# Two-layer modulated trunk: bidirectional gated recurrence, differential attention, gMLP

A Trainium2 kernel in Tile, and a series of changes to it. Each change is traced through the code, then its result is given.

The kernel keeps 768 tokens feature-major in 16 residual tiles, normalises and modulates them in `h_tile`, and splits each result into a high and a low `F32R` part so that three matmuls stand for one fp32 product. `run_layer` walks a list of projection jobs: the first four accumulate while `h_tile` produces their inputs, the rest run one after another, and each job's handler evacuates PSUM with ScalarE, VectorE or both. Unit results go to DRAM scratch or stay in `Q3` tiles, after which 16 output projections add them to the residual. PSUM is fully assigned: two `pp` slots of two banks each and four `a1` slots of one bank each. Tile orders engines and DMAs by tracked accesses, and rotating tags such as `K3`, `Q3` and `T3` hand a slot on only after its last reader.

## The inputs

The reference program's inputs, by name, type and shape:

~~~text
x: float32 [1, 512, 2048]
c: float32 [1, 2048]
ctx: float32 [1, 256, 2048]
c_ctx: float32 [2048]
ada_w: float32 [2, 2048, 6144]
ada_b: float32 [2, 6144]
norm_w: float32 [2, 2048]
w_in: float32 [2, 2048, 8192]
gmlp_ln_w: float32 [2, 512]
gmlp_ln_b: float32 [2, 512]
gmlp_ws: float32 [2, 4, 128, 128]
gmlp_bs: float32 [2, 4, 128]
hgrn_lower_bounds: float32 [2, 2, 512]
hgrn_norm_w: float32 [2, 128]
diff_lambda: float32 [2, 4, 128]
diff_subln_w: float32 [2, 256]
w_out: float32 [2, 2048, 2048]
final_norm_w: float32 [2048]
~~~

## The kernel

This version passes the check below.

~~~python
import math
from contextlib import ExitStack
import numpy as np
import concourse.bass as bass
import concourse.tile as tile
from concourse import mybir
from concourse.masks import make_identity
from concourse._compat import with_exitstack
F32 = mybir.dt.float32
F32R = mybir.dt.float32r
U8 = mybir.dt.uint8
BF16 = mybir.dt.bfloat16
AF = mybir.ActivationFunctionType
ALU = mybir.AluOpType
AX = mybir.AxisListType
PSUM = bass.MemoryType.PSUM
DRAM = bass.MemoryType.DRAM
P = 128
D = 2048
KT = D // P
LAT = 512
CTX = 256
T = LAT + CTX
NCH = T // P
NLAT = LAT // P
DEPTH = 2
EPS = 1e-6
SCALE = 128 ** -0.5
LEVELS = 7
FWD = (4, 5, 0, 1, 2, 3)
BWD = (5, 4, 3, 2, 1, 0)
COL = dict(au=0, av=4, az=8, bq=12, bi=16, bff=20, bfb=24, bz=28, cq=32, ck=40, cv=48, cz=56)
def view(t, offset, dims):
    return bass.AP(t.tensor, t.offset + offset, [list(t.ap[0])] + [list(d) for d in dims])
@with_exitstack
def trunk(
    ctx: ExitStack,
    tc: tile.TileContext,
    xT, cc, ada_w, ada_b, norm_w, w_in, w_out, ln_w, ln_b, ws, bs, lbs,
    hnorm, dlam, subln, fnorm, rope, masks, sel, out,
):
    nc = tc.nc
    V, S, G, PE, SP = nc.vector, nc.scalar, nc.gpsimd, nc.tensor, nc.sync
    cp = ctx.enter_context(tc.tile_pool(name="cp", bufs=1))
    ap = ctx.enter_context(tc.tile_pool(name="ap", bufs=1))
    wp = ctx.enter_context(tc.tile_pool(name="wp", bufs=1))
    gp = ctx.enter_context(tc.tile_pool(name="gp", bufs=1))
    sp = ctx.enter_context(tc.tile_pool(name="sp", bufs=3))
    ps = ctx.enter_context(tc.tile_pool(name="ps", bufs=1, space=PSUM))
    dp = ctx.enter_context(tc.tile_pool(name="dp", bufs=1, space=DRAM))
    uid = [0]
    def nm(s):
        uid[0] += 1
        return f"{s}_{uid[0]}"
    BUFS = dict(A6=2, B6=2, C6=2, K3=4, Q3=4, T3=4, WT=2)
    def g6(tag, dt=F32, shape=(P, 2, T)):
        return gp.tile(list(shape), dt, tag=tag, bufs=BUFS[tag], name=nm(tag))
    def g3(tag, dt=F32, shape=(P, T)):
        return gp.tile(list(shape), dt, tag=tag, bufs=BUFS[tag], name=nm(tag))
    def small(tag, shape, dt=F32, bufs=3):
        return sp.tile(list(shape), dt, tag=tag, bufs=bufs, name=nm(tag))
    def p_main(shape=(P, T)):
        return ps.tile(list(shape), F32, tag="pp", bufs=2, name=nm("pp"))
    def p_one(shape):
        return ps.tile(list(shape), F32, tag="a1", bufs=4, name=nm("a1"))
    def chunk_banks(n):
        return [(c, min(c + 4, n), p_one([P, 4, P])) for c in range(0, n, 4)]
    def const(name, shape, dt=F32):
        return cp.tile(list(shape), dt, tag=name, name=name)
    def load_const(name, src, shape, dt=F32, eng=None):
        t = const(name, shape, dt)
        (eng or S).dma_start(t, src)
        return t
    ident = const("ident", [P, P])
    make_identity(nc, ident)
    fold = const("fold", [P, 32])
    V.tensor_reduce(fold, view(ident, 0, [[1, 32], [32, 4]]), axis=AX.X, op=ALU.add)
    ones = const("ones", [P, P])
    G.memset(ones, 1.0)
    mean_col = const("mean_col", [P, 1])
    G.memset(mean_col, 1.0 / D)
    mhalf = const("mhalf", [P, 8])
    G.memset(mhalf, -0.5)
    cc_s = load_const("cc_s", cc, [P, KT, 2], eng=SP)
    sel_s = load_const("sel_s", sel, [P, 2])
    sg_c = g3("T3", shape=(P, KT, 2))
    S.activation(sg_c, cc_s, AF.Sigmoid)
    V.tensor_tensor(cc_s, cc_s, sg_c, op=ALU.mult)
    sc = g3("T3", shape=(P, KT, 32))
    G.memset(sc, 0.0)
    V.tensor_copy(sc[:, :, 0:2], cc_s)
    def broadcast6(t2d, n):
        return view(t2d, 0, [[0, n], [1, P]])
    xslots = []
    def xslot_reset():
        xslots.clear()
    def xslot(i):
        if 8 <= i < 12:
            return g3("Q3")
        if i % 2 == 0:
            xslots.append(g6("A6" if i < 4 else "B6" if i < 8 else "C6"))
        return xslots[-1][:, i % 2, :]
    def square_into(acc, src, n, first, eng):
        if first:
            S.activation(acc[:, :n], src[:, :n], AF.Square)
            return
        sq = g3("T3")
        S.activation(sq[:, :n], src[:, :n], AF.Square)
        eng.tensor_tensor(acc[:, :n], acc[:, :n], sq[:, :n], op=ALU.add)
    def rstd_broadcast(acc, n):
        nt = n // P
        pm = p_one([P, 8])
        for j in range(nt):
            PE.matmul(pm[:, j : j + 1], acc[:, j * P : (j + 1) * P], mean_col, start=True, stop=True)
        ms = small("ms", [P, 8], bufs=1)
        V.tensor_scalar(ms[:, :nt], pm[:, :nt], EPS, None, op0=ALU.add)
        rs = small("rs", [P, 8], bufs=1)
        G.tensor_tensor(rs[:, :nt], ms[:, :nt], mhalf[:, :nt], op=ALU.pow)
        dg = g3("T3", shape=(P, NCH, P))
        V.tensor_tensor(
            dg[:, :nt, :], broadcast6(ident, nt), view(rs, 0, [[1, nt], [0, P]]), op=ALU.mult
        )
        dgf = dg.rearrange("p a b -> p (a b)")
        rb = g3("WT")
        for lo in range(0, n, 512):
            hi = min(lo + 512, n)
            pb = p_one([P, 512])
            PE.matmul(pb[:, : hi - lo], ones, dgf[:, lo:hi], start=True, stop=True)
            S.copy(rb[:, lo:hi], pb[:, : hi - lo])
        return rb
    adaT = [const(f"adaT{l}", [P, 48, 2]) for l in range(DEPTH)]
    gmul = [const(f"gmul{l}", [P, KT, 2]) for l in range(DEPTH)]
    adab_s, normw_s = [], []
    for l in range(DEPTH):
        adab_s.append(load_const(f"adab{l}", ada_b[l], [P, 48]))
        normw_s.append(load_const(f"normw{l}", norm_w[l], [P, KT]))
    def ada_finish(l, n0, nn, pt):
        V.tensor_tensor(
            adaT[l][:, n0 : n0 + nn, :], pt, view(adab_s[l], n0, [[1, nn], [0, 2]]), op=ALU.add
        )
        if KT <= n0 < 2 * KT:
            k0 = n0 - KT
            V.scalar_tensor_tensor(
                gmul[l][:, k0 : k0 + nn, :],
                adaT[l][:, n0 : n0 + nn, :],
                1.0,
                view(normw_s[l], k0, [[1, nn], [0, 2]]),
                op0=ALU.add,
                op1=ALU.mult,
            )
    def ada_src(l, kt, n, c0, w):
        return ada_w[l, kt * P : (kt + n) * P, c0 : c0 + w].rearrange("(k p) n -> p k n", p=P)
    def ada_pe(l, n0):
        pa = p_one([P, 260])
        kt = 0
        while kt < KT:
            nk = min(3, KT - kt)
            wt = g3("K3", shape=(P, 3, 256))
            SP.dma_start(wt[:, :nk, :], ada_src(l, kt, nk, n0 * P, 256))
            for k in range(nk):
                j = (kt + k) % 4
                PE.matmul(
                    pa[32 * j : 32 * j + 32, :256],
                    sc[:, kt + k, :],
                    wt[:, k, :],
                    start=(kt + k < 4),
                    stop=(kt + k >= KT - 4),
                    tile_position=(0, 32 * j),
                )
            kt += nk
        sb = g3("T3", shape=(P, 256))
        V.tensor_copy(sb, pa[:, :256])
        pt = pa[:, 256:260].rearrange("p (n i) -> p n i", i=2)
        for n in range(2):
            PE.matmul(pt[:, n, :], sb[:, n * P : (n + 1) * P], sel_s, start=True, stop=True)
        ada_finish(l, n0, 2, pt)
    def ada_dve(l, nb):
        acc = gp.tile([P, 2, 256], F32, tag="acc", bufs=1, name=nm("acc"))
        for kt in range(KT):
            if kt % 2 == 0:
                wt = wp.tile([P, 2, 256], F32, tag="adas", bufs=2, name=nm("adas"))
                SP.dma_start(wt, ada_src(l, kt, 2, nb * 256, 256))
            for i in range(2):
                sca = cc_s[:, kt, i : i + 1]
                if kt == 0:
                    V.tensor_scalar(acc[:, i, :], wt[:, 0, :], sca, None, op0=ALU.mult)
                else:
                    V.scalar_tensor_tensor(
                        acc[:, i, :], wt[:, kt % 2, :], sca, acc[:, i, :], op0=ALU.mult, op1=ALU.add
                    )
            yield
        tr = g3("T3", shape=(P, 16, 32))
        V.transpose(tr.rearrange("p a b -> p (a b)"), acc.rearrange("p a b -> p (a b)"))
        red = small("red", [P, 16], bufs=2)
        V.tensor_reduce(red, tr, axis=AX.X, op=ALU.add)
        pt = p_one([P, 2, 2])
        for q in range(4):
            PE.matmul(
                pt[32 * q : 32 * q + 32, :, :],
                fold,
                view(red, q, [[4, 2], [8, 2]]),
                start=True,
                stop=True,
                tile_position=(0, 32 * q),
            )
        ada_finish(l, 2 * nb, 2, pt)
    def act_tiles(i):
        hi = ap.tile([P, T], F32R, tag=f"hi{i}", bufs=1, name=nm(f"hi{i}"))
        lo = ap.tile([P, T], F32R, tag=f"lo{i}", bufs=1, name=nm(f"lo{i}"))
        return hi, lo
    def h_tile(l, kt, x, rb):
        hi, lo = act_tiles(kt)
        t = g3("T3")
        for i, (a, b) in enumerate(((0, LAT), (LAT, T))):
            shift = adaT[l][:, kt, i : i + 1]
            V.scalar_tensor_tensor(
                t[:, a:b], x[:, a:b], gmul[l][:, kt, i : i + 1], rb[:, a:b], op0=ALU.mult, op1=ALU.mult
            )
            S.activation(hi[:, a:b], t[:, a:b], AF.Identity, bias=shift)
            V.scalar_tensor_tensor(
                lo[:, a:b], t[:, a:b], shift, hi[:, a:b].bitcast(F32), op0=ALU.add, op1=ALU.subtract
            )
        return hi, lo
    def split_into(hi, lo, src):
        S.copy(hi, src)
        V.tensor_tensor(lo, src, hi.bitcast(F32), op=ALU.subtract)
    def w_split(raw, n=4):
        wh = wp.tile([P, 4, P], F32R, tag="wh", bufs=5, name=nm("wh"))
        wl = wp.tile([P, 4, P], F32R, tag="wl", bufs=5, name=nm("wl"))
        split_into(wh, wl, raw)
        return wh, wl
    def weights(src):
        return [w_quarter(src, g) for g in range(4)]
    def w_quarter(src, g):
        raw = wp.tile([P, 4, P], F32, tag="raw", bufs=5, name=nm("raw"))
        SP.dma_start(raw, src[:, 4 * g : 4 * g + 4, :])
        return w_split(raw)
    def tok_weights(src):
        out = []
        for g in range(8):
            raw = wp.tile([P, 2, 2, P], F32, tag="raw", bufs=5, name=nm("raw"))
            SP.dma_start(
                raw.rearrange("p c k n -> p c (k n)"),
                src[:, :, 2 * g : 2 * g + 2, :].rearrange("c p k n -> p c (k n)"),
            )
            wh = wp.tile([P, 2, 2 * P], F32R, tag="wh", bufs=5, name=nm("wh"))
            wl = wp.tile([P, 2, 2 * P], F32R, tag="wl", bufs=5, name=nm("wl"))
            split_into(
                wh.rearrange("p k (c n) -> p k c n", c=2),
                wl.rearrange("p k (c n) -> p k c n", c=2),
                raw.rearrange("p c k n -> p k c n"),
            )
            out.append((wh, wl))
        return out
    class TokProj:
        def __init__(self, nch):
            self.nch = nch
            self.banks = [(0, 4, ps.tile([P, 4, 2 * P], F32, tag="pp", bufs=2, name=nm("pp")))]
            if nch > 4:
                self.banks.append((4, 6, p_one([P, 2, 2 * P])))
        def mm(self, ws, acts):
            for g, (wh, wl) in enumerate(ws):
                for k in range(2):
                    kt = 2 * g + k
                    hi, lo = acts[kt]
                    for a, b, bank in self.banks:
                        for c in range(a, b):
                            cs = slice(c * P, (c + 1) * P)
                            for i, (x, w) in enumerate(((hi, wh), (hi, wl), (lo, wh))):
                                PE.matmul(
                                    bank[:, c - a, :],
                                    x[:, cs],
                                    w[:, k, :],
                                    start=(kt == 0 and i == 0 and c % 2 == 0),
                                    stop=(kt == KT - 1 and i == 2),
                                    skip_group_check=True,
                                )
    def mm_group(pt, wq, acts, g, ks=range(4), only=None):
        wh, wl = wq
        for k in ks:
            kt = 4 * g + k
            hi, lo = acts[kt]
            for i, (w, a) in enumerate(((wh, hi), (wh, lo), (wl, hi))):
                for dst, s in only or pt.ranges():
                    PE.matmul(
                        dst, w[:, k, :], a[:, s], start=(kt == 0 and i == 0), stop=(kt == KT - 1 and i == 2)
                    )
    yscr = [[dp.tile([P, T], F32, tag=f"y{l}_{j}", name=f"y{l}_{j}") for j in range(12)] for l in range(DEPTH)]
    xscr = [dp.tile([P, T], F32, tag=f"x1_{j}", name=f"x1_{j}") for j in range(KT)]
    rope_c = rope_s = mask_s = fn_s = None
    lnw_s, lnb_s, hn_s, sub_s, nlam, lb_s, oml_s = {}, {}, {}, {}, {}, {}, {}
    def prepare():
        nonlocal rope_c, rope_s, mask_s, fn_s
        mask_s = const("mask", [P, LEVELS, P], U8)
        for lv in range(0, LEVELS, 4):
            n = min(4, LEVELS - lv)
            mask_f = g3("T3", shape=(P, 4, P))
            S.dma_start(mask_f[:, :n, :], masks[:, lv : lv + n, :])
            V.tensor_copy(mask_s[:, lv : lv + n, :], mask_f[:, :n, :])
        rope_c = load_const("rope_c", rope[0], [P, LAT])
        rope_s = load_const("rope_s", rope[1], [P, LAT])
        fn_s = load_const("fn_s", fnorm, [P, KT])
        for l in range(DEPTH):
            lnw_s[l] = load_const(f"lnw{l}", ln_w[l], [P, 4])
            lnb_s[l] = load_const(f"lnb{l}", ln_b[l], [P, 4])
            hn_s[l] = load_const(f"hn{l}", hnorm[l], [P, 1])
            lam_init = 0.8 - 0.6 * math.exp(-0.3 * l)
            s0 = load_const(f"sub{l}", subln[l], [P, 2])
            V.tensor_scalar(s0, s0, 1.0 - lam_init, None, op0=ALU.mult)
            sub_s[l] = s0
            dl = load_const(f"dl{l}", dlam[l], [P, 4])
            pr = small("lpr", [P, 2], bufs=1)
            V.tensor_tensor(pr, view(dl, 0, [[2, 2]]), view(dl, 1, [[2, 2]]), op=ALU.mult)
            pl = p_one([P, 2])
            PE.matmul(pl, ones, pr, start=True, stop=True)
            ex = small("lex", [P, 2], bufs=1)
            S.activation(ex, pl, AF.Exp)
            nl = const(f"nlam{l}", [P, 1])
            V.scalar_tensor_tensor(nl, ex[:, 1:2], -lam_init, ex[:, 0:1], op0=ALU.add, op1=ALU.subtract)
            nlam[l] = nl
        lbt = load_const("lbt", lbs, [P, 2, DEPTH, 4])
        mx = small("lbm", [P, 2, 4], bufs=1)
        V.tensor_tensor(mx, lbt[:, :, 0, :], lbt[:, :, 1, :], op=ALU.max)
        e = g3("T3", shape=(P, 2, DEPTH, 4))
        for j in range(DEPTH):
            V.tensor_tensor(e[:, :, j, :], lbt[:, :, j, :], mx, op=ALU.subtract)
        S.activation(e, e, AF.Exp)
        sm = small("lbsum", [P, 2, 4], bufs=1)
        V.tensor_tensor(sm, e[:, :, 0, :], e[:, :, 1, :], op=ALU.add)
        rc = small("lbr", [P, 2, 4], bufs=1)
        V.reciprocal(rc, sm)
        for j in range(DEPTH):
            V.tensor_tensor(e[:, :, j, :], e[:, :, j, :], rc, op=ALU.mult)
        lb = const("lb1", [P, 2, 4])
        V.tensor_tensor(lb, e[:, :, 0, :], e[:, :, 1, :], op=ALU.add)
        V.tensor_tensor(lb, lb, e[:, :, 0, :], op=ALU.subtract)
        om = const("oml1", [P, 2, 4])
        V.tensor_scalar(om, lb, -1.0, 1.0, op0=ALU.mult, op1=ALU.add)
        lb_s[1], oml_s[1] = lb, om
    class Proj:
        def __init__(self, width, split=False):
            if split:
                self.parts = [(p_one([P, 512]), a, min(a + 512, width)) for a in range(0, width, 512)]
            else:
                t = p_main()
                self.ap = t
                self.parts = [(t, 0, width)]
        def seg(self, n):
            for t, a, b in self.parts:
                if a < n:
                    e = min(b, n)
                    yield t[:, : e - a], slice(a, e)
        def ranges(self):
            for t, a, b in self.parts:
                for c in range(a, b, 512):
                    e = min(c + 512, b)
                    yield t[:, c - a : e - a], slice(c, e)
        def act(self, dst, func, n, scale=1.0):
            for src, s in self.seg(n):
                if func == AF.Copy:
                    S.copy(dst[:, s], src)
                else:
                    S.activation(dst[:, s], src, func, scale=scale)
        def mul(self, dst, other, n, w=None):
            for src, s in self.seg(n):
                if w is None:
                    V.tensor_tensor(dst[:, s], src, other[:, s], op=ALU.mult)
                else:
                    V.scalar_tensor_tensor(dst[:, s], src, w, other[:, s], op0=ALU.mult, op1=ALU.mult)
    class Layer:
        def __init__(self, l):
            self.l = l
            self.n = T if l < DEPTH - 1 else LAT
            self.nch = self.n // P
    def transpose_all(src, n):
        banks = chunk_banks(n)
        for a, b, pt in banks:
            for c in range(a, b):
                PE.transpose(pt[:, c - a, :], src[:, c * P : (c + 1) * P], ident)
        return banks
    class Hgrn:
        def __init__(self, L, hd):
            self.L, self.hd = L, hd
        def jobs(self):
            h = self.hd
            out = [
                (COL["bff"] + h, True, lambda p: self.gate(p, 0)),
                (COL["bfb"] + h, True, lambda p: self.gate(p, 1)),
                (COL["bq"] + h, False, self.query),
                (COL["bz"] + h, False, self.out_gate),
            ]
            if h % 2 == 0:
                out.append((COL["bi"] + h, True, self.value, "tok"))
            return out
        def gate(self, p, d):
            l = self.L.l
            if d == 0:
                self.F2 = g6("B6")
                self.K2 = g6("A6")
            f = self.F2[:, 1 - d, :]
            k = self.K2[:, d, :]
            p.act(f, AF.Sigmoid, T)
            p.act(k, AF.Sigmoid, T, scale=-1.0)
            if l > 0:
                om = oml_s[l][:, d, self.hd : self.hd + 1]
                lb = lb_s[l][:, d, self.hd : self.hd + 1]
                V.tensor_scalar(f, f, om, lb, op0=ALU.mult, op1=ALU.add)
                G.tensor_scalar(k, k, om, None, op0=ALU.mult)
        def query(self, p):
            L = self.L
            n, nch = L.n, L.nch
            sg = g3("T3")
            p.act(sg, AF.Sigmoid, n)
            q = g3("T3")
            p.mul(q, sg, n)
            F2, K2 = self.F2, self.K2
            self.Q2 = Q2 = g6("C6")
            V.tensor_tensor(Q2[:, :, :n], F2[:, :, :n], view(q, 0, [[0, 2], [1, n]]), op=ALU.mult)
            ks = g3("T3")
            G.tensor_tensor(ks[:, :n], K2[:, 0, :n], K2[:, 1, :n], op=ALU.add)
            self.SC = SC = g3("K3", shape=(P, NCH, P))
            for a, b, pt in chunk_banks(nch):
                for c in range(a, b):
                    cs = slice(c * P, (c + 1) * P)
                    PE.matmul(pt[:, c - a, :], ks[:, cs], q[:, cs], start=True, stop=True)
                V.tensor_tensor(SC[:, a:b, :], pt[:, : b - a, :], broadcast6(ident, b - a), op=ALU.mult)
            Tb = g6("K3", shape=(P, 2, T // 2))
            tot, stride = F2, T
            other, ostride = Tb, T // 2
            for lv in range(LEVELS):
                m = 1 << lv
                km = g3("T3")
                S.copy(
                    km[:, :n].rearrange("p (j h i) -> p j h i", h=2, i=m),
                    view(K2, 0, [[2 * m, n // (2 * m)], [T + m, 2], [1, m]]),
                )
                for a, b, pt in chunk_banks(nch):
                    for c in range(a, b):
                        PE.matmul(
                            pt[:, c - a, :],
                            km[:, c * P : (c + 1) * P],
                            view(Q2, c * P, [[2 * m, 64 // m], [T + m, 2], [1, m]]),
                            start=True,
                            stop=True,
                        )
                    V.copy_predicated(SC[:, a:b, :], broadcast6(mask_s[:, lv, :], b - a), pt[:, : b - a, :])
                J, Jq = T // (2 * m), n // (2 * m)
                qv = view(Q2, 0, [[T + m, 2], [2 * m, Jq], [1, m]])
                V.tensor_tensor(qv, qv, view(tot, 1, [[stride - 1, 2], [2, Jq], [0, m]]), op=ALU.mult)
                kf = view(K2, 0, [[2 * m, J], [1, m]])
                G.tensor_tensor(kf, kf, view(tot, stride + 1, [[2, J], [0, m]]), op=ALU.mult)
                kb = view(K2, T + m, [[2 * m, J], [1, m]])
                G.tensor_tensor(kb, kb, view(tot, 0, [[2, J], [0, m]]), op=ALU.mult)
                G.tensor_tensor(
                    view(other, 0, [[ostride, 2], [1, J]]),
                    view(tot, 0, [[stride, 2], [2, J]]),
                    view(tot, 1, [[stride, 2], [2, J]]),
                    op=ALU.mult,
                )
                tot, other = other, tot
                stride, ostride = ostride, stride
            self.tot, self.tstride = tot, stride
            self.Kt = []
            for d in range(2):
                kt = g3("Q3", shape=(P, NCH, P))
                for a, b, pt in transpose_all(K2[:, d, :], NCH):
                    S.copy(kt[:, a:b, :], pt[:, : b - a, :])
                self.Kt.append(kt)
            if self.hd % 2 == 1:
                self.mix()
        def value(self, p):
            heads = (self, self.sibling)
            for j, u in enumerate(heads):
                u.vt = g3("K3", shape=(P, NCH, P))
                for a, b, bank in p.banks:
                    src = bank[:, :, j * P : (j + 1) * P]
                    if j == 0:
                        V.tensor_copy(u.vt[:, a:b, :], src)
                    else:
                        S.copy(u.vt[:, a:b, :], src)
            self.mix()
            self.finish()
        def mix(self):
            L, vt = self.L, self.vt
            states = []
            for d, order in ((0, FWD), (1, BWD)):
                banks = chunk_banks(NCH)
                pk = lambda c: banks[c // 4][2][:, c % 4, :]
                for c in order[:-1]:
                    PE.matmul(pk(c), self.Kt[d][:, c, :], vt[:, c, :], start=True, stop=True)
                st = g3("Q3", shape=(P, NCH, P))
                for i in range(NCH - 1):
                    c, nx = order[i], order[i + 1]
                    if i == 0:
                        V.tensor_copy(st[:, nx, :], pk(c))
                    else:
                        tt = view(self.tot, (1 - d) * self.tstride + c, [[1, 1]])
                        V.scalar_tensor_tensor(
                            st[:, nx, :], st[:, c, :], tt, pk(c), op0=ALU.mult, op1=ALU.add
                        )
                states.append(st)
            self.o = o = g3("WT", shape=(P, NCH, P))
            ms = small("hms", [P, 8])
            for c in range(L.nch):
                po = p_one([P, P])
                cs = slice(c * P, (c + 1) * P)
                ops = [(self.SC[:, c, :], vt[:, c, :])]
                if c != FWD[0]:
                    ops.append((self.Q2[:, 1, cs], states[0][:, c, :]))
                if c != BWD[0]:
                    ops.append((self.Q2[:, 0, cs], states[1][:, c, :]))
                for i, (a, b) in enumerate(ops):
                    PE.matmul(po, a, b, start=(i == 0), stop=(i == len(ops) - 1))
                V.tensor_copy(o[:, c, :], po)
                junk = small("junk", [P, 256], BF16, bufs=1)
                S.activation(junk[:, :P], po, AF.Square, accum_out=ms[:, c : c + 1])
            nch = L.nch
            V.tensor_scalar(ms[:, :nch], ms[:, :nch], 1.0 / P, EPS, op0=ALU.mult, op1=ALU.add)
            rs = small("hrs", [P, 8])
            G.tensor_tensor(rs[:, :nch], ms[:, :nch], mhalf[:, :nch], op=ALU.pow)
            V.tensor_tensor(o[:, :nch, :], o[:, :nch, :], view(rs, 0, [[1, nch], [0, P]]), op=ALU.mult)
        def out_gate(self, p):
            L = self.L
            n, nch = L.n, L.nch
            sg = g3("T3")
            p.act(sg, AF.Sigmoid, n)
            self.y = g3("WT")
            p.mul(self.y, sg, n, hn_s[L.l][:, 0:1])
            if self.hd % 2 == 1:
                self.finish()
        def finish(self):
            L, y = self.L, self.y
            n, nch = L.n, L.nch
            y3 = y.rearrange("p (a b) -> p a b", b=P)
            for a, b, pt in transpose_all(self.o.rearrange("p a b -> p (a b)"), nch):
                V.tensor_tensor(y3[:, a:b, :], y3[:, a:b, :], pt[:, : b - a, :], op=ALU.mult)
            SP.dma_start(yscr[L.l][self.hd][:, :n], y[:, :n])
    class Attn:
        def __init__(self, L, hd):
            self.L, self.hd = L, hd
            self.k, self.q = [None, None], [None, None]
        def jobs(self):
            h = 2 * self.hd
            out = []
            for key, ctxn, fn in (("cz", False, self.out_gate), ("ck", True, self.key), ("cv", True, self.value), ("cq", False, self.query)):
                if key == "cv":
                    out.append((COL[key] + h, ctxn, fn, "tok"))
                    continue
                for m in range(2):
                    out.append((COL[key] + h + m, ctxn, lambda p, m=m, fn=fn: fn(p, m)))
            return out
        def rotate(self, pt, n, tag):
            p = pt.ap
            sw = g3("T3")
            for a, b in ((0, 32), (32, 0), (64, 96), (96, 64)):
                S.copy(sw[a : a + 32, :LAT], p[b : b + 32, :LAT])
            r = g3("T3")
            V.tensor_tensor(r[:, :LAT], p[:, :LAT], rope_c, op=ALU.mult)
            if n > LAT:
                S.copy(r[:, LAT:n], p[:, LAT:n])
            V.tensor_tensor(sw[:, :LAT], sw[:, :LAT], rope_s, op=ALU.mult)
            V.tensor_tensor(r[:, :LAT], r[:, :LAT], sw[:, :LAT], op=ALU.add)
            hi, lo = g3(tag, F32R), g3(tag, F32R)
            split_into(hi[:, :n], lo[:, :n], r[:, :n])
            return hi, lo
        def key(self, p, m):
            self.k[m] = self.rotate(p, T, "K3")
        def value(self, p):
            self.vh = g6("A6", F32R, (P, NCH, 2 * P))
            self.vl = g6("A6", F32R, (P, NCH, 2 * P))
            for a, b, bank in p.banks:
                split_into(self.vh[:, a:b, :], self.vl[:, a:b, :], bank)
        def out_gate(self, p, m):
            n = self.L.n
            if m == 0:
                self.g = g6("B6")
            sg = g3("T3")
            p.act(sg, AF.Sigmoid, n)
            p.mul(self.g[:, m, :], sg, n, sub_s[self.L.l][:, m : m + 1])
        def query(self, p, m):
            self.q[m] = self.rotate(p, self.L.n, "Q3")
            if m == 1:
                nq = self.L.nch
                st = [self.scores(0)]
                for qt in range(nq):
                    if qt + 1 < nq:
                        st.append(self.scores(qt + 1))
                    self.mix(qt, *st[qt])
                for mm in range(2):
                    SP.dma_start(yscr[self.L.l][4 + 2 * self.hd + mm][:, : self.L.n], self.g[:, mm, : self.L.n])
        def scores(self, qt):
            l = self.L.l
            k0 = 0 if qt < NLAT else LAT
            nk = T - k0
            c0 = k0 // P
            qs = slice(qt * P, (qt + 1) * P)
            pr = g6("C6")
            mx = small("mx", [P, 2])
            sm = small("sm", [P, 2])
            parts = [(lo, min(lo + 512, nk)) for lo in range(0, nk, 512)]
            sums = small("sums", [P, 2, 2])
            for m in range(2):
                (kh, kl), (qh, ql) = self.k[m], self.q[m]
                pts = [p_one([P, 512]) for _ in parts]
                for (lo, hi), pt in zip(parts, pts):
                    for i, (a, b) in enumerate(((qh, kh), (qh, kl), (ql, kh))):
                        PE.matmul(
                            pt[:, : hi - lo], a[:, qs], b[:, k0 + lo : k0 + hi], start=(i == 0), stop=(i == 2)
                        )
                nb = small("nb", [P, 1])
                for i, ((lo, hi), pt) in enumerate(zip(parts, pts)):
                    V.tensor_reduce(mx[:, i : i + 1], pt[:, : hi - lo], axis=AX.X, op=ALU.max)
                if len(parts) == 2:
                    V.tensor_scalar(nb, mx[:, 0:1], mx[:, 1:2], -SCALE, op0=ALU.max, op1=ALU.mult)
                else:
                    V.tensor_scalar(nb, mx[:, 0:1], -SCALE, None, op0=ALU.mult)
                for i, ((lo, hi), pt) in enumerate(zip(parts, pts)):
                    S.activation(
                        pr[:, m, lo:hi],
                        pt[:, : hi - lo],
                        AF.Exp,
                        bias=nb,
                        scale=SCALE,
                        accum_out=sums[:, m, i : i + 1] if len(parts) == 2 else sm[:, m : m + 1],
                    )
                mx = small("mx", [P, 2])
            if len(parts) == 2:
                V.tensor_tensor(sm, sums[:, :, 0], sums[:, :, 1], op=ALU.add)
            rc = small("rc", [P, 1])
            V.reciprocal(rc, sm[:, 1:2])
            cf = small("cf", [P, 1])
            V.scalar_tensor_tensor(cf, sm[:, 0:1], nlam[l][:, 0:1], rc, op0=ALU.mult, op1=ALU.mult)
            w = pr[:, 0, :]
            V.scalar_tensor_tensor(w[:, :nk], pr[:, 1, :nk], cf, w[:, :nk], op0=ALU.mult, op1=ALU.add)
            return w, sm, nk // P, c0
        def mix(self, qt, w, sm, nkc, c0):
            qs = slice(qt * P, (qt + 1) * P)
            wh, wl = g3("WT", F32R, (P, NCH, P)), g3("WT", F32R, (P, NCH, P))
            for a, b, pt in transpose_all(w, nkc):
                split_into(wh[:, a:b, :], wl[:, a:b, :], pt[:, : b - a, :])
            po = p_one([P, 2 * P])
            cnt = 0
            for c in range(nkc):
                for a, b in ((wh, self.vh), (wh, self.vl), (wl, self.vh)):
                    PE.matmul(po, a[:, c, :], b[:, c0 + c, :], start=(cnt == 0), stop=(cnt == 3 * nkc - 1))
                    cnt += 1
            ms = small("ams", [P, 1])
            junk = small("junk", [P, 256], BF16, bufs=1)
            S.activation(junk, po, AF.Square, scale=1.0 / 16.0, accum_out=ms)
            e0 = small("e0", [P, 1])
            V.scalar_tensor_tensor(e0, sm[:, 0:1], EPS, sm[:, 0:1], op0=ALU.mult, op1=ALU.mult)
            V.tensor_tensor(e0, e0, ms, op=ALU.add)
            rs = small("ars", [P, 1])
            G.tensor_tensor(rs, e0, mhalf[:, 0:1], op=ALU.pow)
            o = small("ao", [P, 2 * P], bufs=2)
            V.tensor_scalar(o, po, rs, None, op0=ALU.mult)
            pt = p_one([P, 2, P])
            for m in range(2):
                PE.transpose(pt[:, m, :], o[:, m * P : (m + 1) * P], ident)
            V.tensor_tensor(self.g[:, :, qs], self.g[:, :, qs], pt, op=ALU.mult)
    class Gmlp:
        def __init__(self, L):
            self.L = L
            self.s = [None] * 4
            self.y = [None] * 4
        def jobs(self):
            out = [(COL["av"] + 2 * j, False, lambda p, j=j: self.value(p, j), "tok") for j in range(2)]
            for key, fn in (("au", self.up), ("az", self.out_gate)):
                for h in range(4):
                    out.append((COL[key] + h, False, lambda p, h=h, fn=fn: fn(p, h)))
            return out
        def value(self, p, j):
            L = self.L
            nch = L.nch
            if j == 0:
                self.vt = [g6("A6", shape=(P, 3, 512)) for _ in range((nch + 2) // 3)]
                self.cst = g6("C6", shape=(P, 3, 512))
                SP.dma_start(self.cst[:, 0, :], ws[L.l])
                SP.dma_start(self.cst[:, 1, :], bs[L.l].to_broadcast([P, 512]))
            js = slice(j * 2 * P, (j + 1) * 2 * P)
            for a, b, bank in p.banks:
                for i, vt in enumerate(self.vt):
                    u, w = max(a, 3 * i), min(b, 3 * i + 3)
                    if u < w:
                        S.activation(vt[:, u - 3 * i : w - 3 * i, js], bank[:, u - a : w - a, :], AF.Gelu)
            if j == 1:
                self.mix()
        def mix(self):
            L = self.L
            l, n, nch = L.l, L.n, L.nch
            mv = small("mv", [P, NCH, 2], bufs=1)
            for c in range(nch):
                st = small("bst", [P, 6])
                V.bn_stats(st, self.vt[c // 3][:, c % 3, :])
                V.bn_aggr(mv[:, c, :], st)
            ve = small("ve", [P, 8], bufs=1)
            V.tensor_scalar(ve[:, :nch], mv[:, :nch, 1], EPS, None, op0=ALU.add)
            rs = small("lrs", [P, 8], bufs=1)
            G.tensor_tensor(rs[:, :nch], ve[:, :nch], mhalf[:, :nch], op=ALU.pow)
            for c in range(nch):
                v = self.vt[c // 3][:, c % 3, :]
                V.tensor_scalar(v, v, mv[:, c, 0:1], rs[:, c : c + 1], op0=ALU.subtract, op1=ALU.mult)
            prs = p_one([P, 512])
            PE.matmul(prs, ones, self.cst[:, 0, :], start=True, stop=True)
            for h in range(4):
                hs = slice(h * P, (h + 1) * P)
                b = self.cst[:, 1, hs]
                V.scalar_tensor_tensor(b, prs[:, hs], lnb_s[l][:, h : h + 1], b, op0=ALU.mult, op1=ALU.add)
            for h in range(4):
                hs = slice(h * P, (h + 1) * P)
                s = g3("Q3", shape=(P, NCH, P))
                for a, b, pt in chunk_banks(nch):
                    for c in range(a, b):
                        PE.matmul(
                            pt[:, c - a, :], self.vt[c // 3][:, c % 3, hs], self.cst[:, 0, hs], start=True, stop=True
                        )
                    V.scalar_tensor_tensor(
                        s[:, a:b, :],
                        pt[:, : b - a, :],
                        lnw_s[l][:, h : h + 1],
                        broadcast6(self.cst[:, 1, hs], b - a),
                        op0=ALU.mult,
                        op1=ALU.add,
                    )
                self.s[h] = s.rearrange("p a b -> p (a b)")
        def up(self, p, h):
            n = self.L.n
            gu = g3("T3")
            p.act(gu, AF.Gelu, n)
            G.tensor_tensor(self.s[h][:, :n], self.s[h][:, :n], gu[:, :n], op=ALU.mult)
        def out_gate(self, p, h):
            n = self.L.n
            sg = g3("T3")
            p.act(sg, AF.Sigmoid, n)
            p.mul(sg, sg, n)
            y = self.s[h]
            V.tensor_tensor(y[:, :n], y[:, :n], sg[:, :n], op=ALU.mult)
            self.y[h] = y
    LEAD = 4
    FILL = dict(Hgrn=3, Attn=8, Gmlp=7, Out=10)
    def advance(fill, n):
        for _ in range(n):
            if next(fill, 0) == 0:
                break
    def run_layer(l, xs, rb, pre, fillers):
        L = Layer(l)
        units = [Hgrn(L, h) for h in range(4)] + [Attn(L, h) for h in range(4)]
        units[0].sibling, units[2].sibling = units[1], units[3]
        gm = Gmlp(L)
        units.append(gm)
        owner = [u for u in units for j in u.jobs()]
        jobs = [j for u in units for j in u.jobs()]
        width = lambda j: T if (j[1] or L.n == T) else LAT
        acts = []
        lead = jobs[:LEAD]
        is_tok = lambda j: len(j) > 3
        load = lambda j: tok_weights(w_in[l, j[0] : j[0] + 2]) if is_tok(j) else weights(w_in[l, j[0]])
        late = L.n == T
        pts = [Proj(LAT if late and i == LEAD - 1 else width(j), split=(i >= 2)) for i, j in enumerate(lead)]
        for g in range(4):
            qs = [w_quarter(w_in[l, j[0]], g) for j in lead]
            for pair in range(2):
                k0 = 4 * g + 2 * pair
                pre(k0 // 2 + 2)
                for kt in (k0, k0 + 1):
                    acts.append(h_tile(l, kt, xs[kt], rb))
                for j, wq, pt in zip(lead, qs, pts):
                    mm_group(pt, wq, acts, g, range(2 * pair, 2 * pair + 2))
        if late:
            wq = weights(w_in[l, lead[-1][0]])
            extra = p_one([P, 512])
            pts[-1].parts.append((extra, LAT, T))
            for g in range(4):
                mm_group(pts[-1], wq[g], acts, g, only=[(extra[:, : T - LAT], slice(LAT, T))])
        rest = jobs[LEAD:]
        nxt = load(rest[0])
        for j, pt in zip(lead, pts):
            j[2](pt)
        for i, j in enumerate(rest):
            if is_tok(j):
                pt = TokProj(NCH if width(j) == T else NLAT)
                pt.mm(nxt, acts)
            else:
                pt = Proj(width(j))
                for g in range(4):
                    mm_group(pt, nxt[g], acts, g)
            nxt = load(rest[i + 1]) if i + 1 < len(rest) else weights(w_out[l, 0])
            j[2](pt)
            advance(fillers, FILL[type(owner[i + LEAD]).__name__])
        n = L.n
        acts = []
        for pos in range(KT):
            hi, lo = act_tiles(pos)
            if pos < 12:
                raw = g3("T3")
                SP.dma_start(raw[:, :n], yscr[l][pos][:, :n])
            else:
                raw = gm.y[pos - 12]
            split_into(hi[:, :n], lo[:, :n], raw[:, :n])
            acts.append((hi, lo))
        xslot_reset()
        xs2 = []
        acc = g3("WT")
        for m in range(KT):
            pt = Proj(n)
            x = xslot(m)
            src = xT[m] if l == 0 else xscr[m]
            SP.dma_start(x[:, :n], src[:, :n])
            for g in range(4):
                mm_group(pt, nxt[g], acts, g)
            if m + 1 < KT:
                nxt = weights(w_out[l, m + 1])
            for i, (a, b) in enumerate(((0, LAT), (LAT, n))):
                if a < b:
                    V.scalar_tensor_tensor(
                        x[:, a:b], pt.ap[:, a:b], adaT[l][:, 2 * KT + m, i : i + 1], x[:, a:b], op0=ALU.mult, op1=ALU.add
                    )
            if l < DEPTH - 1:
                SP.dma_start(xscr[m], x)
            square_into(acc, x, n, m == 0, V if m == KT - 1 else G)
            advance(fillers, FILL["Out"] if m < KT - 3 else 1000 if m == KT - 3 else 0)
            if l == DEPTH - 1:
                G.tensor_scalar(x[:, :n], x[:, :n], fn_s[:, m : m + 1], None, op0=ALU.mult)
            xs2.append(x)
        return xs2, rstd_broadcast(acc, n)
    def pre0(pair):
        if pair < KT // 2:
            ada_pe(0, 2 * pair)
            ada_pe(0, KT + 2 * pair)
        if pair == 3:
            prepare()
    xs = []
    acc = g3("WT")
    for kt in range(KT):
        x = xslot(kt)
        SP.dma_start(x, xT[kt])
        square_into(acc, x, T, kt == 0, V)
        xs.append(x)
    pre0(0)
    rb = rstd_broadcast(acc, T)
    pre0(1)
    def fill():
        for l, b0 in ((0, 16), (1, 0)):
            for b in range(b0, 24):
                yield from ada_dve(l, b)
    xs, rb = run_layer(0, xs, rb, pre0, fill())
    xs, rb = run_layer(1, xs, rb, lambda g: None, iter(()))
    for m in range(KT):
        x = xs[m]
        (G if m % 3 == 2 else V).tensor_tensor(x[:, :LAT], x[:, :LAT], rb[:, :LAT], op=ALU.mult)
        SP.dma_start(out[m], x[:, :LAT])
def _rope_tables():
    f = np.float32
    rows = LAT // 64
    row_ids = np.repeat(np.arange(rows, dtype=f), 64)
    col_ids = np.tile(np.arange(64, dtype=f), rows)
    inv = (f(10000.0) ** (-np.arange(0, 64, 2, dtype=f) / f(64))).astype(f)
    cos, sin = np.zeros((P, LAT), f), np.zeros((P, LAT), f)
    for base, ids in ((0, row_ids), (64, col_ids)):
        ang = (inv[:, None] * ids[None, :]).astype(f)
        cos[base : base + 32] = cos[base + 32 : base + 64] = np.cos(ang)
        sin[base : base + 32] = -np.sin(ang)
        sin[base + 32 : base + 64] = np.sin(ang)
    return np.stack([cos, sin])
def _level_masks():
    s, t = np.arange(P)[:, None], np.arange(P)[None, :]
    m = np.zeros((P, LEVELS, P), np.float32)
    for lv in range(LEVELS):
        b = 1 << lv
        m[:, lv, :] = (s // (2 * b) == t // (2 * b)) & (s // b != t // b)
    return m
def _layouts(i):
    a = {k: np.asarray(v) for k, v in i.items()}
    sel = np.zeros((P, 2), np.float32)
    for j in range(4):
        sel[32 * j, 0] = sel[32 * j + 1, 1] = 1.0
    def cols(v, n):
        return v.reshape(v.shape[:-1] + (n, P)).swapaxes(-1, -2)
    def wtiles(w):
        l, k, n = w.shape
        return w.reshape(l, k // P, P, n // P, P).transpose(0, 3, 2, 1, 4)
    d = dict(
        xT=np.concatenate([a["x"][0], a["ctx"][0]], 0).T.reshape(KT, P, T),
        cc=np.stack([a["c"][0], a["c_ctx"]], 1).reshape(KT, P, 2).transpose(1, 0, 2),
        ada_w=a["ada_w"],
        ada_b=cols(a["ada_b"], 48),
        norm_w=cols(a["norm_w"], KT),
        w_in=wtiles(a["w_in"]),
        w_out=wtiles(np.roll(a["w_out"], -512, axis=1)),
        ln_w=cols(a["gmlp_ln_w"], 4),
        ln_b=cols(a["gmlp_ln_b"], 4),
        ws=a["gmlp_ws"].transpose(0, 3, 1, 2).reshape(DEPTH, P, 4 * P),
        bs=a["gmlp_bs"].reshape(DEPTH, 1, 4 * P),
        lbs=cols(a["hgrn_lower_bounds"], 4).transpose(2, 0, 1, 3),
        hnorm=cols(a["hgrn_norm_w"], 1),
        dlam=a["diff_lambda"].transpose(0, 2, 1),
        subln=cols(a["diff_subln_w"], 2),
        fnorm=cols(a["final_norm_w"], KT),
        rope=_rope_tables(),
        masks=_level_masks(),
        sel=sel,
    )
    return {k: np.ascontiguousarray(v) for k, v in d.items()}
def kernel(**inputs):
    import concourse.bacc as _bacc
    from concourse.bass_utils import run_bass_kernel_spmd as _run
    nc = _bacc.Bacc("TRN2", target_bir_lowering=False, num_devices=1, dynamic_dma_scratch_size=1024)
    arrays, args = {}, []
    for name, a in _layouts(inputs).items():
        arrays[f"in_{name}_dram"] = a
        args.append(
            nc.dram_tensor(f"in_{name}_dram", a.shape, mybir.dt.from_np(a.dtype), kind="ExternalInput").ap()
        )
    args.append(nc.dram_tensor("out_0_dram", (KT, P, LAT), F32, kind="ExternalOutput").ap())
    with tile.TileContext(nc, schedule_with_timeline_sim=True) as tc:
        trunk(tc, *args)
    r = _run(nc, [arrays], core_ids=[0])
    got = r.results[0]["out_0_dram"]
    return np.ascontiguousarray(got.reshape(D, LAT).T).reshape(1, LAT, D)
~~~

## The check

Each version is built for the chip and then run in the instruction-level simulator with its race detector on. The run must end, and the outputs must be finite and agree with the reference within bounds. A version can fail by a data race (a PSUM bank conflict among them), a semaphore race, a deadlock, NaN or inf, wrong values, a read of memory that it has not written, or a refusal by the build. The simulator fills memory that was never written with NaN and refuses most reads of bytes that still belong to an earlier tile. Tile gives a tile its slot at its first write; tiles of one tag take their slots in the order in which the code first writes them, while other ready work may be reordered; a deadlock over slots is found when the kernel is built.

## Change 1, to the kernel above

~~~diff
--- before.py
+++ after.py
@@ -319,15 +319,15 @@
             V.scalar_tensor_tensor(nl, ex[:, 1:2], -lam_init, ex[:, 0:1], op0=ALU.add, op1=ALU.subtract)
             nlam[l] = nl
         lbt = load_const("lbt", lbs, [P, 2, DEPTH, 4])
-        mx = small("lbm", [P, 2, 4], bufs=1)
+        mx = small("lbm", [P, 2, 4])
         V.tensor_tensor(mx, lbt[:, :, 0, :], lbt[:, :, 1, :], op=ALU.max)
-        e = g3("T3", shape=(P, 2, DEPTH, 4))
+        e = const("lbe", [P, 2, DEPTH, 4])
         for j in range(DEPTH):
             V.tensor_tensor(e[:, :, j, :], lbt[:, :, j, :], mx, op=ALU.subtract)
         S.activation(e, e, AF.Exp)
-        sm = small("lbsum", [P, 2, 4], bufs=1)
+        sm = small("lbsum", [P, 2, 4])
         V.tensor_tensor(sm, e[:, :, 0, :], e[:, :, 1, :], op=ALU.add)
-        rc = small("lbr", [P, 2, 4], bufs=1)
+        rc = small("lbr", [P, 2, 4])
         V.reciprocal(rc, sm)
         for j in range(DEPTH):
             V.tensor_tensor(e[:, :, j, :], e[:, :, j, :], rc, op=ALU.mult)
~~~

The change gives the tags `lbm`, `lbsum` and `lbr` in `prepare` the default three buffers and moves `e` from the rotating tag `T3` to its own constant `lbe`. Two things are to be checked: whether the enlarged `sp` and `cp` pools still fit in SBUF beside the others, and whether every element of `e` is written before `AF.Exp` and the later sums read it.

Per partition, `gp` takes 80 KiB, `ap` takes 32 tiles of 3 KiB, or 96 KiB, and `wp` takes 34 KiB. `cp` and `sp` together take about 12.4 KiB with small tiles rounded up to 32 bytes. `lbm`, `lbsum` and `lbr` hold 8 fp32 values, 32 bytes each, so two further buffers for three tags add 192 bytes, and `lbe` adds 64. The sum is about 222.6 KiB. The Trainium skill's page "SBUF — State Buffer" gives 224 KiB per partition, and the kernel sets `dynamic_dma_scratch_size=1024`, so the pools fit even with 1 KiB taken from every partition.

`e` has shape `[P, 2, DEPTH, 4]`, which is 16 values. The loop over `j` in `range(DEPTH)` writes `e[:, :, 0, :]` and `e[:, :, 1, :]`, 8 values each, from `lbt` and `mx`. `S.activation(e, e, AF.Exp)` then reads exactly those 16 and is ordered after both writes by tracked accesses, as are `sm`, `rc` and the sums into `lb1`.

`prepare` runs once, at `pair == 3`, so the single `lbe` buffer serves one tile and nothing waits for its slot.

Verdict: it passes the check.

Result: the version passed the check.

## Change 2, to the kernel above

~~~diff
--- before.py
+++ after.py
@@ -767,11 +767,12 @@
                 for j, wq, pt in zip(lead, qs, pts):
                     mm_group(pt, wq, acts, g, range(2 * pair, 2 * pair + 2))
         if late:
-            wq = weights(w_in[l, lead[-1][0]])
-            extra = p_one([P, 512])
-            pts[-1].parts.append((extra, LAT, T))
-            for g in range(4):
-                mm_group(pts[-1], wq[g], acts, g, only=[(extra[:, : T - LAT], slice(LAT, T))])
+            for j, pt in zip(lead[2:], pts[2:]):
+                wq = weights(w_in[l, j[0]])
+                extra = p_one([P, T - LAT])
+                pt.parts.append((extra, LAT, T))
+                for g in range(4):
+                    mm_group(pt, wq[g], acts, g, only=[(extra, slice(LAT, T))])
         rest = jobs[LEAD:]
         nxt = load(rest[0])
         for j, pt in zip(lead, pts):
~~~

The change computes columns `LAT:T` in the late block for both `lead[2]` and `lead[3]`, each into its own `extra` bank appended to that projection's parts. Two things are to be checked: whether the four `a1` slots let the second `extra` get its slot given what `pts[2]` and `pts[3]` hold, and whether `query` gets correct values for columns `LAT:T`, which `pts[2].parts` now lists twice.

`pts[2]` is `Proj(T, split=True)` and holds two `a1` banks; `pts[3]` has `LAT` columns and holds one. The last bank of `ada_pe` comes from `pre(7)`, before `h_tile` 10, and `ada_finish` releases it, so the first `extra` takes the fourth slot. The second `extra` waits. `query` reads only the parts of `pts[2]`: `p.act` on ScalarE and `p.mul` on VectorE need `sg` and `q`, two `T3` tiles that follow the already consumed `t` tiles of `h_tile`. Neither read needs the second `extra`, so both run, the two original banks are released, and the second `extra` gets a slot. The banks `query` asks for later come after it in the tag's order.

The parts of `pts[2]` are 0:512, 512:768 and again 512:768. The main loop accumulates the second over 16 `kt` times three products, and the late `mm_group` repeats the same 48 matmuls into `extra`, starting at `kt == 0` and `i == 0`.

`seg` therefore makes `p.act` and `p.mul` write columns 512:768 of `sg` and `q` twice with equal values. `pts[3]` covers 0:512 and, through its `extra`, 512:768.

Verdict: it passes the check.

Result: the version passed the check.

## Change 3, on top of change 2

~~~diff
--- before.py
+++ after.py
@@ -543,7 +543,7 @@
             h = 2 * self.hd
             out = []
             for key, ctxn, fn in (("cz", False, self.out_gate), ("ck", True, self.key), ("cv", True, self.value), ("cq", False, self.query)):
-                if key == "cv":
+                if key == "cv" and self.L.l > 0:
                     out.append((COL[key] + h, ctxn, fn, "tok"))
                     continue
                 for m in range(2):
@@ -565,11 +565,19 @@
             return hi, lo
         def key(self, p, m):
             self.k[m] = self.rotate(p, T, "K3")
-        def value(self, p):
-            self.vh = g6("A6", F32R, (P, NCH, 2 * P))
-            self.vl = g6("A6", F32R, (P, NCH, 2 * P))
-            for a, b, bank in p.banks:
-                split_into(self.vh[:, a:b, :], self.vl[:, a:b, :], bank)
+        def value(self, p, m=0):
+            if m == 0:
+                self.vh = g6("A6", F32R, (P, NCH, 2 * P))
+                self.vl = g6("A6", F32R, (P, NCH, 2 * P))
+            if isinstance(p, TokProj):
+                for a, b, bank in p.banks:
+                    split_into(self.vh[:, a:b, :], self.vl[:, a:b, :], bank)
+                return
+            raw = g3("T3")
+            p.act(raw, AF.Copy, T)
+            ms = slice(m * P, (m + 1) * P)
+            for a, b, pt in transpose_all(raw, NCH):
+                split_into(self.vh[:, a:b, ms], self.vl[:, a:b, ms], pt[:, : b - a, :])
         def out_gate(self, p, m):
             n = self.L.n
             if m == 0:
@@ -737,7 +745,7 @@
             V.tensor_tensor(y[:, :n], y[:, :n], sg[:, :n], op=ALU.mult)
             self.y[h] = y
     LEAD = 4
-    FILL = dict(Hgrn=3, Attn=8, Gmlp=7, Out=10)
+    FILL = dict(Hgrn=4, Attn=8, Gmlp=9, Out=9)
     def advance(fill, n):
         for _ in range(n):
             if next(fill, 0) == 0:
@@ -756,7 +764,7 @@
         is_tok = lambda j: len(j) > 3
         load = lambda j: tok_weights(w_in[l, j[0] : j[0] + 2]) if is_tok(j) else weights(w_in[l, j[0]])
         late = L.n == T
-        pts = [Proj(LAT if late and i == LEAD - 1 else width(j), split=(i >= 2)) for i, j in enumerate(lead)]
+        pts = [Proj(LAT if late and i >= 2 else width(j), split=(i >= 2)) for i, j in enumerate(lead)]
         for g in range(4):
             qs = [w_quarter(w_in[l, j[0]], g) for j in lead]
             for pair in range(2):
~~~

The change projects layer 0's attention values feature-major and transposes them in `value`, narrows `pts[2]` to `LAT` columns, and alters the `FILL` counts. Two things are to be checked: whether the two calls of `value` fill `vh` and `vl` in the token-major layout that `mix` reads, and whether `pts[2]` and `pts[3]` with their `extra` banks cover all `T` columns within the four `a1` slots.

In layer 0 the `cv` key yields two jobs per head, `m` 0 and 1. The first allocates `vh` and `vl`. Each copies its 768 columns into `raw` and transposes six 128-column chunks, so partitions become tokens and columns become the 128 features of block `m`. `split_into` writes them to `[:, a:b, ms]` for `a:b` of 0:4 and 4:6. Two calls fill six chunks of 256 columns, with block `m` at `m * P`, the order in which `mix` multiplies `b[:, c0 + c, :]`. Layer 1 passes a `TokProj` and takes the early return.

`pts[2]` and `pts[3]` now hold one `a1` bank each for columns 0:512. The late loop adds one `extra` each for 512:768, accumulated over all 16 `kt`. That makes four banks for four slots, after the banks of `ada_pe` are released. `query` then frees two by reading `pts[2]`.

`FILL` steps before the output loop are 14·4 + 32·8 + 10·9 = 402. The gate columns of `adaT[0]` come from eight `ada_dve` blocks of 16 yields and are complete at step 129, before the output loop reads them; the 1000 steps granted at `m == KT - 3` finish any block of layer 1 still left.

Verdict: it passes the check.

Result: the version passed the check.

## Change 4, to the kernel above

~~~diff
--- before.py
+++ after.py
@@ -756,7 +756,7 @@
         is_tok = lambda j: len(j) > 3
         load = lambda j: tok_weights(w_in[l, j[0] : j[0] + 2]) if is_tok(j) else weights(w_in[l, j[0]])
         late = L.n == T
-        pts = [Proj(LAT if late and i == LEAD - 1 else width(j), split=(i >= 2)) for i, j in enumerate(lead)]
+        pts = [Proj(LAT if late and i >= 2 else width(j), split=(i >= 2)) for i, j in enumerate(lead)]
         for g in range(4):
             qs = [w_quarter(w_in[l, j[0]], g) for j in lead]
             for pair in range(2):
~~~

The change builds both `pts[2]` and `pts[3]` with `LAT` columns in the layer where `late` is true, leaving the late block as it was. Two things are to be checked: whether columns `LAT:T` of the projection for `lead[2]` are computed before `query` uses `sg` and `q` up to `n`, and whether the `a1` slots suffice for `pts[2]`, `pts[3]`, `extra` and the banks of `ada_pe`.

In layer 0 `late` is true, so `pts[2]` is `Proj(LAT, split=True)` with the single part 0:512. The late block takes `lead[-1]`, the output gate, and appends `extra` to `pts[-1]` alone. No matmul computes columns 512:768 for `lead[2]`, whose handler is `query`.

`query` runs with `n` equal to 768. `seg(n)` yields only the one part, so `p.act(sg, AF.Sigmoid, n)` and `p.mul(q, sg, n)` write columns 0:512 of `sg` and `q`. `V.tensor_tensor(Q2[:, :, :n], ...)` then reads `view(q, 0, [[0, 2], [1, n]])`, all 768 columns. `q` is a `T3` tile in a reused slot. The `T3` tiles written just before `sg` and `q` are the `t` tiles of `h_tile` 12 to 15, each filled over all 768 columns, so bytes 2048:3072 of `q` still belong to an earlier `t`. The read is refused, and on a chip those stale values would enter `Q2`.

The slots do not fail: `pts[2]`, `pts[3]` and `extra` hold one `a1` bank each, and `ada_pe` has two in the main loop.

Verdict: it reads memory that it has not written, or goes out of bounds.

Result: the version read memory that it had not written, or went out of bounds.

~~~text
RuntimeError: Attempt to read data for sbuf tensor T3_316_1526 (id: 329) accessed memory that's potentially conflicting with
  - T3_269_1300 (line 59, id: 283)
~~~

## Change 5, on top of change 3

~~~diff
--- before.py
+++ after.py
@@ -543,7 +543,7 @@
             h = 2 * self.hd
             out = []
             for key, ctxn, fn in (("cz", False, self.out_gate), ("ck", True, self.key), ("cv", True, self.value), ("cq", False, self.query)):
-                if key == "cv" and self.L.l > 0:
+                if key == "cv":
                     out.append((COL[key] + h, ctxn, fn, "tok"))
                     continue
                 for m in range(2):
@@ -764,7 +764,7 @@
         is_tok = lambda j: len(j) > 3
         load = lambda j: tok_weights(w_in[l, j[0] : j[0] + 2]) if is_tok(j) else weights(w_in[l, j[0]])
         late = L.n == T
-        pts = [Proj(LAT if late and i >= 2 else width(j), split=(i >= 2)) for i, j in enumerate(lead)]
+        pts = [Proj(LAT if late and i == LEAD - 1 else width(j), split=(i >= 2)) for i, j in enumerate(lead)]
         for g in range(4):
             qs = [w_quarter(w_in[l, j[0]], g) for j in lead]
             for pair in range(2):
@@ -775,12 +775,11 @@
                 for j, wq, pt in zip(lead, qs, pts):
                     mm_group(pt, wq, acts, g, range(2 * pair, 2 * pair + 2))
         if late:
-            for j, pt in zip(lead[2:], pts[2:]):
-                wq = weights(w_in[l, j[0]])
-                extra = p_one([P, T - LAT])
-                pt.parts.append((extra, LAT, T))
-                for g in range(4):
-                    mm_group(pt, wq[g], acts, g, only=[(extra, slice(LAT, T))])
+            wq = weights(w_in[l, lead[-1][0]])
+            extra = p_one([P, 512])
+            pts[-1].parts.append((extra, LAT, T))
+            for g in range(4):
+                mm_group(pts[-1], wq[g], acts, g, only=[(extra[:, : T - LAT], slice(LAT, T))])
         rest = jobs[LEAD:]
         nxt = load(rest[0])
         for j, pt in zip(lead, pts):
~~~

The change returns layer 0's attention values to token-major projection and restores the full-width `pts[2]` and the single `extra` bank, keeping the extended `value` and the `FILL` counts. Two things are to be checked: whether `value`, called without `m`, allocates and fills `vh` and `vl` from every `TokProj` bank, and whether `pts[2]`, `pts[3]` and `extra` cover all `T` columns within the four `a1` slots.

The `cv` jobs carry `"tok"` in both layers, so `j[2](pt)` calls `value(p)` with `m` at its default 0. That branch allocates `vh` and `vl`, and `isinstance(p, TokProj)` selects the loop over `p.banks`. `cv` is marked for context, so `width(j)` is `T` and `TokProj(NCH)` has banks for chunks 0:4 and 4:6. `split_into` fills `[:, 0:4, :]` and `[:, 4:6, :]`, all six chunks of 256 columns, and the return skips the transposing path.

In layer 0 `pts[2]` holds two `a1` banks, for 0:512 and 512:768, and `pts[3]` holds one for 0:512. In the main loop the fourth slot serves `ada_pe` and the `pl` of `prepare`; `pre(8)` and `pre(9)` allocate nothing. `extra` then takes that slot and supplies columns 512:768 of `pts[3]`. `query` reads `pts[2]` first and frees two banks for its own two.

Before the output loop, `FILL` advances 14·4 + 28·8 + 10·9 = 370 steps. The gate columns of `adaT[0]` are complete at step 129, and the 1000 steps granted at `m == KT - 3` exhaust the remaining blocks of the 512-yield generator.

Verdict: it passes the check.

Result: the version passed the check.
